# A change to a kernel

A Trainium2 kernel in Tile. Each change is traced through the code before it is run; then its result is given, and at the end why.

## The inputs

From the reference program:

~~~python
D_MODEL = 2048
BATCH = 1
SEQ = 256
DEPTH = 1
CHUNK = 64
N_MEM = 256
D_MIX = D_MODEL
DN_HEAD_DIM = 128
DN_HEADS = (D_MIX // 2) // DN_HEAD_DIM
DN_WIDTH = DN_HEADS * DN_HEAD_DIM
DN_CONV = 4
MLA_NOPE = 128
MLA_ROPE = 64
MLA_V = 128
MLA_HEADS = (D_MIX - DN_WIDTH) // MLA_V
MLA_Q_RANK = 512
MLA_KV_RANK = 256
ROPE_BASE = 10000.0
Q_BLOCK = 128
XA_HEADS = 4
XA_HEAD_DIM = D_MODEL // XA_HEADS
D_FF = ((8 * D_MODEL // 3 + 255) // 256) * 256
FFN_CONV = 3
EPS = 1e-6
kernel_name = "hybrid_deltanet_mla_memxattn_convffn"
~~~

The reference program's inputs, by name, type and shape:

~~~text
x: float32 [1, 256, 2048]
mem: float32 [1, 256, 2048]
positions: int32 [1, 256]
norm_mix: float32 [1, 2048]
w_in: float32 [1, 2048, 4944]
dn_conv: float32 [1, 4, 3072]
dn_a_log: float32 [1, 8]
dn_dt_bias: float32 [1, 8]
dn_out_norm: float32 [1, 128]
mla_q_norm: float32 [1, 512]
mla_w_qb: float32 [1, 512, 1536]
mla_kv_norm: float32 [1, 256]
mla_w_kvb: float32 [1, 256, 2048]
w_out: float32 [1, 2048, 2048]
mem_norm: float32 [2048]
norm_xattn: float32 [1, 2048]
xa_wq: float32 [1, 2048, 2048]
xa_wk: float32 [1, 2048, 2048]
xa_wv: float32 [1, 2048, 2048]
xa_wo: float32 [1, 2048, 2048]
norm_ffn: float32 [1, 2048]
ffn_w_up: float32 [1, 2048, 11264]
ffn_conv: float32 [1, 3, 11264]
ffn_conv_bias: float32 [1, 11264]
ffn_w_down: float32 [1, 5632, 2048]
norm_final: float32 [2048]
~~~

## The kernel

This version passes the check below. Parts that the changes do not touch are left out, as marked.

~~~python
import math
from contextlib import ExitStack
import numpy as np
import concourse.bass as bass
import concourse.tile as tile
from concourse import mybir
F32 = mybir.dt.float32
F32R = mybir.dt.float32r
I32 = mybir.dt.int32
AF = mybir.ActivationFunctionType
ALU = mybir.AluOpType
AX = mybir.AxisListType
PSUM = bass.MemoryType.PSUM
P = 128
T = 256
D = 2048
KC = D // P
DFF = 5632
NF = DFF // P
NH = 8
EPS = 1e-6
NEG = -1e30
LEVELS = (2, 4, 8, 16, 32, 64)
_c = 0
def _take(n):
    global _c
    r = _c
    _c += n
    return r
C_MIX, C_XA, C_FFN, C_FIN, C_MEM = (_take(KC) for _ in range(5))
C_QN, C_KVN = _take(4), _take(2)
C_DNC = _take(24 * 4)
C_FC = _take(88 * 3)
C_FB = _take(88)
C_ON = _take(1)
C_AL, C_DT = _take(1), _take(1)
NSM = _c
# ... lines 38 to 46 stand in the diff
    const = ctx.enter_context(tc.tile_pool(name="const", bufs=1))
    wpool = ctx.enter_context(tc.tile_pool(name="wpool", bufs=4))
    small = ctx.enter_context(tc.tile_pool(name="small", bufs=2))
    abpool = ctx.enter_context(tc.tile_pool(name="abpool", bufs=4))
    pg = ctx.enter_context(tc.tile_pool(name="pg", bufs=3, space=PSUM))
# ... lines 52 to 72 stand in the diff
    def gemm_block(w, nb, x):
        ps = psg()
        for hf in range(2):
            wh, wl = load_w(w[2 * nb + hf])
            for j in range(8):
                k = 8 * hf + j
                kstep(ps, wh[:, j * P:(j + 1) * P], wl[:, j * P:(j + 1) * P], x(k), k == 0, k == KC - 1)
        return ps
    def halves(ps, out):
        t = small.tile([P, T], F32, name="half", tag="half", bufs=3)
        S.copy(t, ps[:, T:2 * T])
        V.tensor_add(out, ps[:, 0:T], t)
    def split(hi, lo, src):
        S.copy(hi, src)
        V.tensor_sub(lo, src, hi.bitcast(F32))
    def split_gain(dst, src, g):
        S.activation(dst[:, 0:T], src, AF.Identity, scale=g)
        V.scalar_tensor_tensor(dst[:, T:2 * T], src, g, dst[:, 0:T].bitcast(F32), ALU.mult, ALU.subtract)
    def accum_sq(acc, src, first):
        if first:
            S.activation(acc, src, AF.Square)
# ... lines 94 to 104 stand in the diff
        ps = psa()
        PE.matmul(ps[:, :T], ones, ssq_acc, start=True, stop=True)
        r = small.tile([P, T], F32, name=nm, tag="rstd", bufs=2)
        S.activation(r, ps[:, :T], AF.Sqrt, scale=1.0 / n, bias=eps)
        V.reciprocal(r, r)
        return r
    u = hl_tile("u")
    with ExitStack() as ph:
        p1 = ph.enter_context(tc.tile_pool(name="p1", bufs=1))
        co = p1.tile([P, NCO], F32, name="co")
        tri = co[:, K_U:K_U + P]
# ... lines 116 to 181 stand in the diff
            nn = mp.tile([P, T], F32, name="nn", tag="m1k", bufs=4)
            cos = mp.tile([P, T], F32, name="cos")
            sin = mp.tile([P, T], F32, name="sin")
            V.tensor_copy(ang, posi)
            V.tensor_scalar(ang, ang, co[:, K_INV:K_INV + 1], None, ALU.mult)
            MAGIC = 1.5 * 2.0 ** 23
            V.tensor_scalar(nn, ang, 1.0 / (2 * math.pi), None, ALU.mult)
            V.tensor_scalar(nn, nn, MAGIC, None, ALU.add)
            V.tensor_scalar(nn, nn, MAGIC, None, ALU.subtract)
            c1 = 6.28125
            c2 = float(np.float32(np.round((2 * math.pi - c1) * 2 ** 20) / 2 ** 20))
            c3 = 2 * math.pi - c1 - c2
            for cc in (c1, c2, c3):
                V.scalar_tensor_tensor(ang, nn, -cc, ang, ALU.mult, ALU.add)
            V.tensor_scalar(ang, ang, 3.1415925, -3.1415925, ALU.min, ALU.max)
            S.activation(sin, ang, AF.Sin)
# ... lines 198 to 205 stand in the diff
            for i in range(4):
                in_block(i, ql[:, i])
# ... lines 208 to 217 stand in the diff
            kpe = mp.tile([P, T], F32, name="kpe")
            def rope(x1, x2, o1, o2, n):
                t = mp.tile([P, T], F32, name="rt", tag="m1k", bufs=4)
                V.tensor_mul(o1[:n], x1[:n], cos[:n])
                V.tensor_mul(t[:n], x2[:n], sin[:n])
                V.tensor_sub(o1[:n], o1[:n], t[:n])
                V.tensor_mul(o2[:n], x2[:n], cos[:n])
                V.tensor_mul(t[:n], x1[:n], sin[:n])
                V.tensor_add(o2[:n], o2[:n], t[:n])
            k1 = mp.tile([P, T], F32, name="k1", tag="ro", bufs=2)
            k2 = mp.tile([P, T], F32, name="k2", tag="ro", bufs=2)
# ... lines 229 to 232 left out
            rb, ra = slice(64, 72), slice(96, 104)
            S.activation(ex[rb], ex[rb], AF.Sigmoid)
            V.tensor_scalar(ex[ra], ex[ra], sm[ra, C_DT:C_DT + 1], None, ALU.add)
            sp = mp.tile([P, T], F32, name="sp", tag="m1k", bufs=4)
            ea = mp.tile([P, 1], F32, name="ea")
            S.activation(sp[ra], ex[ra], AF.Abs)
            S.activation(sp[ra], sp[ra], AF.Exp, scale=-1.0)
            S.activation(sp[ra], sp[ra], AF.Ln, bias=1.0)
            S.activation(ea[ra], sm[ra, C_AL:C_AL + 1], AF.Exp)
            V.scalar_tensor_tensor(ex[ra], ex[ra], 0.0, sp[ra], ALU.max, ALU.add)
            V.tensor_scalar(ex[ra], ex[ra], ea[ra], -1.0, ALU.mult, ALU.mult)
            ps = psa()
# ... lines 245 to 253 stand in the diff
                wh, wl = load_w(a["w_mla"][4 + i])
                for n in range(2):
                    ps = psg()
                    for k in range(4):
                        kstep(ps, wh[:, sl(4 * n + k)], wl[:, sl(4 * n + k)], qlh[:, k], k == 0, k == 3)
                    halves(ps, outs[n])
            for i in range(2):
                x1 = mp.tile([P, T], F32, name="qx1", tag="m1k", bufs=4)
                x2 = mp.tile([P, T], F32, name="qx2", tag="m1k", bufs=4)
                q_tile(i, (x1, x2))
                o1 = mp.tile([P, T], F32, name="o1", tag="ro", bufs=2)
                o2 = mp.tile([P, T], F32, name="o2", tag="ro", bufs=2)
                rope(x1, x2, o1, o2, P)
                for r in range(4):
                    h = 4 * i + r
                    b = 64 * (h % 2)
                    nc.gpsimd.dma_start(qpe[b:b + 32, h // 2, :], o1[32 * r:32 * r + 32])
                    nc.gpsimd.dma_start(qpe[b + 32:b + 64, h // 2, :], o2[32 * r:32 * r + 32])
            SC = float((P + 64) ** -0.5)
# ... lines 273 to 285 stand in the diff
                                 accum_out=st[:, 2 + i:3 + i])
# ... lines 287 to 304 stand in the diff
                    for k in range(2):
                        kstep(ps, wh[:, sl(2 * n + k)], wl[:, sl(2 * n + k)], clh[:, k], k == 0, k == 1)
                    halves(ps, kn[:, n])
                wh, wl = load_w(a["w_mla"][2 + i])
                for t in range(2):
                    ps = psg()
                    for k in range(2):
                        xh, xl = clh[:, k, sl(t)], clh[:, k, T + t * P:T + (t + 1) * P]
                        wk = slice(k * 512, (k + 1) * 512)
                        PE.matmul(ps, xh, wh[:, wk], start=(k == 0), stop=False)
                        PE.matmul(ps, xh, wl[:, wk], start=False, stop=False)
                        PE.matmul(ps, xl, wh[:, wk], start=False, stop=(k == 1))
                    S.copy(vm[:, t], ps)
                for j in range(2):
                    qn = mp.tile([P, 2, T], F32, name="qn", bufs=2)
# ... lines 320 to 328 stand in the diff
        def mm4(ps, lhs, rhs, start=True, stop=True, skip=False):
            for h in range(4):
# ... lines 331 to 453 stand in the diff
        for c in range(8):
            mt = mpl.tile([P, 2, T], F32, name="mt", bufs=2)
            nc.sync.dma_start(mt, a["mem"][:, 2 * c:2 * c + 2, :])
            for j in range(2):
                k = 2 * c + j
                split_gain(mh(k), mt[:, j], sm[:, C_MEM + k:C_MEM + k + 1])
                accum_sq(macc, mt[:, j], k == 0)
        rsm = rstd_row(macc, D, "rsm")
        ps = psa()
        for t in range(2):
            PE.matmul(ps[:, t:t + 1], macc[:, t * P:(t + 1) * P], ones[:, 0:1], start=True, stop=True)
        rmc = small.tile([P, 2], F32, name="rmc")
        S.activation(rmc, ps[:, 0:2], AF.Sqrt, scale=1.0 / D, bias=eps)
# ... lines 467 to 474 stand in the diff
            split_gain(xq(n), hT[:, n], sm[:, C_XA + n:C_XA + n + 1])
            accum_sq(xacc, hT[:, n], n == 0)
        kT = xp.tile([P, KC, T], F32, name="kT")
        vv = xp.tile([P, 2, D], F32, name="vv")
        def normed(ps, r, dst):
            halves(ps, dst)
            V.tensor_mul(dst, dst, r)
        for n in range(KC):
            normed(gemm_block(a["xa_wk"], n, mh), rsm, kT[:, n])
        for n in range(4):
            pss = [psg(), psg()]
            for c in range(8):
                wh, wl = load_w(a["xa_wv"][8 * n + c])
                for j in range(2):
                    k = 2 * c + j
                    wk = slice(j * 512, (j + 1) * 512)
                    for t in range(2):
                        xh, xl = mh(k)[:, t * P:(t + 1) * P], mh(k)[:, T + t * P:T + (t + 1) * P]
                        PE.matmul(pss[t], xh, wh[:, wk], start=(k == 0), stop=False)
                        PE.matmul(pss[t], xh, wl[:, wk], start=False, stop=False)
                        PE.matmul(pss[t], xl, wh[:, wk], start=False, stop=(k == KC - 1))
            for t in range(2):
# ... lines 497 to 508 stand in the diff
            split(kh[:, :, 0:T], kh[:, :, T:2 * T], kT[:, 4 * h:4 * h + 4])
# ... lines 510 to 522 stand in the diff
                V.tensor_scalar(st[:, 0:1], st[:, 0:1], XS, None, ALU.mult)
                S.activation(s, s, AF.Exp, bias=st[:, 0:1], scale=XS, accum_out=st[:, 1:2])
# ... lines 525 to 539 stand in the diff
            add_res(gemm_block(a["xa_wo"], n, xo), n)
        fx = hl_tile("fx")
        facc = small.tile([P, T], F32, name="facc", tag="acc", bufs=2)
        for n in range(KC):
            split_gain(fx(n), hT[:, n], sm[:, C_FFN + n:C_FFN + n + 1])
            accum_sq(facc, hT[:, n], n == 0)
# ... lines 546 to 552 stand in the diff
        for b in ub:
            V.memset(b[:, 0:2], 0.0)
        for f in range(NF):
            ys = []
            for w in range(2):
                ps = gemm_block(a["w_up"], 2 * f + w, fx)
# ... lines 559 to 565 stand in the diff
                for j in (1, 2):
                    V.scalar_tensor_tensor(y, b[:, j:j + T], sm[:, cw + j:cw + j + 1], y, ALU.mult, ALU.add)
                if w == 0:
                    S.activation(y, y, AF.Silu)
                ys.append(y)
            V.tensor_mul(ys[0], ys[0], ys[1])
            split(gk(f)[:, 0:T], gk(f)[:, T:2 * T], ys[0])
        oacc = small.tile([P, T], F32, name="oacc", tag="acc", bufs=2)
        for n in range(KC):
            ps = psg()
            for c in range(6):
                nk = 8 if c < 5 else 4
                o = n * NF * P + c * 1024
                wh, wl = load_w(a["w_down"][n, :, c * 1024:c * 1024 + nk * P], nk * P)
                for j in range(nk):
                    k = 8 * c + j
                    kstep(ps, wh[:, j * P:(j + 1) * P], wl[:, j * P:(j + 1) * P], gk(k), k == 0, k == NF - 1)
            add_res(ps, n)
            accum_sq(oacc, hT[:, n], n == 0)
        rso = rstd_row(oacc, D, "rso")
        for n in range(KC):
            V.scalar_tensor_tensor(hT[:, n], hT[:, n], sm[:, C_FIN + n:C_FIN + n + 1], rso, ALU.mult, ALU.mult)
            if n % 4 == 3:
                nc.sync.dma_start(a["out"][:, n - 3:n + 1, :], hT[:, n - 3:n + 1])
def _feat(v):
    return v.reshape(-1, P).T
def _blocks(w):
    k, n = w.shape
    return np.ascontiguousarray(w.reshape(k // P, P, n // P, P).transpose(2, 1, 0, 3)).reshape(n // P, P, k)
def _halves(w):
# ... lines 596 to 602 stand in the diff
    c[:, K_ID:K_ID + P] = np.eye(P)
    c[:, K_ONE:K_ONE + P] = 1.0
    c[:, K_ET:K_ET + P] = np.where(up, 0.0, NEG)
    def lv(s):
        r, q = i[:, None], i[None, :]
        return (r // (2 * s) == q // (2 * s)) & (r % (2 * s) >= s) & (q % (2 * s) < s)
    c[:, K_M1:K_M1 + P] = -lv(1).T.astype(np.float32)
    for n, s in enumerate(LEVELS):
        c[:, K_LV + n * P:K_LV + (n + 1) * P] = lv(s)
    m = np.zeros((P, 3 * P), np.float32)
    q, k = i[:, None] // 64, np.arange(T)[None, :] // 64
    m[:, 0:P] = np.where(k[:, :P] <= q, 0.0, NEG)
    m[:, P:] = np.where(k <= q + 2, 0.0, NEG)
    c[:, K_MLA:K_MLA + 3 * P] = m
    inv = np.float32(10000.0) ** (-np.arange(0, 64, 2, dtype=np.float32) / np.float32(64))
    c[:, K_INV] = np.tile(inv.astype(np.float32), 4)
    return c
def _layout(i):
    f = {k: np.asarray(v) for k, v in i.items()}
    r = {}
    for n in ("x", "mem"):
        r[n] = np.ascontiguousarray(f[n][0].T.reshape(KC, P, T).transpose(1, 0, 2))
    r["pos"] = np.ascontiguousarray(f["positions"].reshape(T))
    r["co"] = _consts()
    sm = np.zeros((P, NSM), np.float32)
    for c, n in ((C_MIX, "norm_mix"), (C_XA, "norm_xattn"), (C_FFN, "norm_ffn"), (C_FIN, "norm_final"),
                 (C_MEM, "mem_norm"), (C_QN, "mla_q_norm"), (C_KVN, "mla_kv_norm"), (C_FB, "ffn_conv_bias"),
                 (C_ON, "dn_out_norm")):
        v = _feat(f[n].reshape(-1))
        sm[:, c:c + v.shape[1]] = v
    sm[:, C_DNC:C_DNC + 96] = f["dn_conv"][0].T.reshape(24, P, 4).transpose(1, 0, 2).reshape(P, 96)
    sm[:, C_FC:C_FC + 264] = f["ffn_conv"][0].T.reshape(88, P, 3).transpose(1, 0, 2).reshape(P, 264)
    sm[96:104, C_AL] = f["dn_a_log"][0]
    sm[96:104, C_DT] = f["dn_dt_bias"][0]
    r["sm"] = sm
    w = f["w_in"][0]
    z = np.zeros((D, 24), np.float32)
    q, k, v, zz = (w[:, j * 1024:(j + 1) * 1024] for j in range(4))
    cols = [w[:, 4112:4624], w[:, 4624:4880], w[:, 4880:4944], w[:, 4096:4104], z, w[:, 4104:4112], z]
    for h in range(NH):
# ... lines 643 to 647 left out
    kb = _blocks(np.ascontiguousarray(kvb[:, :, 0]).reshape(256, 1024))
    tiles = [kb[4 * j:4 * j + 4].transpose(1, 0, 2).reshape(P, 1024) for j in range(2)]
# ... lines 650 to 682 left out
~~~

## The check

Each version is built for the chip and then run in the instruction-level simulator with its race detector on. The run must end, and the outputs must be finite and agree with the reference within bounds. A version can fail by a data race, a semaphore race, a deadlock, NaN or inf, wrong values, a read of memory that it has not written, or a refusal by the build. The simulator fills memory that was never written with NaN and refuses most reads of bytes that still belong to an earlier tile. Tile gives a tile its slot at its first write; tiles of one tag take their slots in the order in which the code first writes them, while other ready work may be reordered; a deadlock over slots is found when the kernel is built.

## Change 1, to the kernel above

~~~diff
--- before.py
+++ after.py
@@ -38,9 +38,10 @@
 _c = 0
 K_ID, K_ONE, K_U, K_ET, K_M1 = (_take(P) for _ in range(5))
 K_LV = _take(P * len(LEVELS))
-K_MLA = _take(3 * P)
 K_INV = _take(1)
 NCO = _c
+K_MLA = _take(3 * P)
+NCA = _c
 def trunk(ctx, tc, a):
     nc = tc.nc
     V, S, PE = nc.vector, nc.scalar, nc.tensor
@@ -52,21 +53,29 @@
     pa = ctx.enter_context(tc.tile_pool(name="pa", bufs=5, space=PSUM))
     def psg():
         return pg.tile([P, 512], F32, name="psg", tag="psg")
-    def psa():
-        return pa.tile([P, 512], F32, name="psa", tag="psa")
-    def hl_half(nm):
-        return abpool.tile([P, 8, 512], F32R, name=nm, tag="hl")
-    def hl_tile(nm):
-        ts = [hl_half(nm + "0"), hl_half(nm + "1")]
+    def psa(tag="a"):
+        return pa.tile([P, 512], F32, name="ps" + tag, tag=tag, bufs=1 if tag == "c" else 2)
+    def hl_half(nm, pool=abpool):
+        return pool.tile([P, 8, 512], F32R, name=nm, tag="hl")
+    def hl_tile(nm, pool=abpool):
+        ts = [hl_half(nm + "0"), hl_half(nm + "1", pool)]
         return lambda k: ts[k // 8][:, k % 8]
-    def load_w(src, n=1024):
-        raw = wpool.tile([P, 1024], F32, name="raw", tag="raw")
-        nc.sync.dma_start(raw[:, :n], src)
+    def split_w(raw, n, pieces=1):
         wh = wpool.tile([P, 1024], F32R, name="wh", tag="wh")
         wl = wpool.tile([P, 1024], F32R, name="wl", tag="wl")
-        S.copy(wh[:, :n], raw[:, :n])
-        V.tensor_sub(wl[:, :n], raw[:, :n], wh[:, :n].bitcast(F32))
+        m = n // pieces
+        for i in range(pieces):
+            c = slice(i * m, (i + 1) * m)
+            S.copy(wh[:, c], raw[:, c])
+            V.tensor_sub(wl[:, c], raw[:, c], wh[:, c].bitcast(F32))
         return wh, wl
+    def load_w(src, n=1024, pieces=1):
+        raw = wpool.tile([P, 1024], F32, name="raw", tag="raw")
+        m = n // pieces
+        for i in range(pieces):
+            c = slice(i * m, (i + 1) * m)
+            nc.sync.dma_start(raw[:, c], src[:, c])
+        return split_w(raw, n, pieces)
     def kstep(ps, wh, wl, xh2, first, last):
         PE.matmul(ps[:, 0:512], wh, xh2, start=first, stop=last, skip_group_check=True)
         PE.matmul(ps[:, 0:256], wl, xh2[:, 0:256], start=False, stop=last, skip_group_check=True)
@@ -94,11 +103,11 @@
         else:
             sq = small.tile([P, T], F32, name="sq", tag="sq")
             S.activation(sq, src, AF.Square)
-            V.tensor_add(acc, acc, sq)
+            nc.gpsimd.tensor_add(acc, acc, sq)
     cg = const.tile([P, 2 * P], F32, name="cg")
     sm = const.tile([P, NSM], F32, name="sm")
     eps = const.tile([P, 1], F32, name="eps")
-    lnq = const.tile([P, 1], F32, name="lnq")
+    epq = const.tile([P, 1], F32, name="epq")
     ones = cg[:, K_ONE:K_ONE + P]
     idn = cg[:, K_ID:K_ID + P]
     def rstd_row(ssq_acc, n, nm):
@@ -116,66 +125,75 @@
         def bc(c0, n):
             return co[:, c0:c0 + P].unsqueeze(1).to_broadcast([P, n, P])
         acc = small.tile([P, T], F32, name="acc", tag="acc", bufs=2)
-        xpool = tc.tile_pool(name="xpool", bufs=2)
-        xpl = xpool.__enter__()
-        for c in range(4):
-            xt = xpl.tile([P, 4, T], F32, name="xt", tag="xt", bufs=2)
-            nc.sync.dma_start(xt, a["x"][:, 4 * c:4 * c + 4, :])
-            if c == 0:
-                nc.sync.dma_start(sm, a["sm"])
-                V.memset(eps, EPS)
-                V.memset(lnq, math.log(P ** -0.5))
-            for j in range(4):
-                k = 4 * c + j
-                split_gain(u(k), xt[:, j], sm[:, C_MIX + k:C_MIX + k + 1])
-            for j in range(4):
-                accum_sq(acc, xt[:, j], c == 0 and j == 0)
-        nc.sync.dma_start(cg, a["co"][:, 0:2 * P])
-        nc.sync.dma_start(co, a["co"])
-        rs0 = rstd_row(acc, D, "rs0")
-        xpool.__exit__(None, None, None)
+        V.memset(eps, EPS)
+        V.memset(epq, P * EPS * EPS)
+        with tc.tile_pool(name="xpool", bufs=1) as xpl:
+            xt = xpl.tile([P, KC, T], F32, name="xt")
+            nc.sync.dma_start(sm[:, 0:KC], a["sm"][:, 0:KC])
+            raw0 = wpool.tile([P, 1024], F32, name="raw", tag="raw")
+            for c in range(4):
+                nc.sync.dma_start(raw0[:, c * 256:(c + 1) * 256], a["w_in"][0][:, c * 256:(c + 1) * 256])
+                nc.sync.dma_start(xt[:, 2 * c:2 * c + 2], a["x"][:, 2 * c:2 * c + 2, :])
+            w0 = [split_w(raw0, 1024, 4)]
+            nc.sync.dma_start(xt[:, 8:12], a["x"][:, 8:12, :])
+            w0.append(load_w(a["w_in"][1], pieces=2))
+            nc.sync.dma_start(xt[:, 12:16], a["x"][:, 12:16, :])
+            for k in range(KC):
+                split_gain(u(k), xt[:, k], sm[:, C_MIX + k:C_MIX + k + 1])
+            ps0 = psg()
+            for k in range(KC):
+                wh, wl = w0[k // 8]
+                j = k % 8
+                kstep(ps0, wh[:, j * P:(j + 1) * P], wl[:, j * P:(j + 1) * P], u(k), k == 0, k == KC - 1)
+            ps1 = gemm_block(a["w_in"], 1, u)
+            nc.sync.dma_start(cg, a["co"][:, 0:2 * P])
+            nc.sync.dma_start(sm[:, KC:NSM], a["sm"][:, KC:NSM])
+            nc.sync.dma_start(co, a["co"][:, 0:NCO])
+            for k in range(KC):
+                accum_sq(acc, xt[:, k], k == 0)
+            rs0 = rstd_row(acc, D, "rs0")
         def in_block(nb, out):
-            ps = gemm_block(a["w_in"], nb, u)
-            halves(ps, out)
+            halves((ps0, ps1)[nb] if nb < 2 else gemm_block(a["w_in"], nb, u), out)
             V.tensor_mul(out, out, rs0)
-        def rsq_row(src_chunks, n, nm, bias=None):
-            ps = psa()
-            m = len(src_chunks)
-            for i, s in enumerate(src_chunks):
-                sq = small.tile([P, T], F32, name="sq", tag="sq")
-                S.activation(sq, s, AF.Square)
-                PE.matmul(ps[:, :T], ones, sq, start=(i == 0), stop=(i == m - 1))
-            r = p1.tile([P, T], F32, name=nm, tag="rsq", bufs=2)
-            S.activation(r, ps[:, :T], AF.Ln, scale=1.0 / n, bias=eps)
-            if bias is None:
-                S.activation(r, r, AF.Exp, scale=-0.5)
-            else:
-                S.activation(r, r, AF.Exp, scale=-0.5, bias=bias)
-            return r
         ex = p1.tile([P, T], F32, name="ex")
         gbT = p1.tile([P, 2, P], F32, name="gbT")
         cbuf = [p1.tile([P, T + 3], F32, name=f"cbuf{i}") for i in range(2)]
         for b in cbuf:
             V.memset(b[:, 0:3], 0.0)
-        qkvT = {}
+        qkv, lkn = {}, {}
         cnt = [0]
-        def dn_qkv(hd, w):
-            nb = 7 + hd * 3 + w
-            cb = cbuf[cnt[0] % 2]
-            cnt[0] += 1
-            in_block(nb, cb[:, 3:3 + T])
-            t = p1.tile([P, T], F32, name=f"qkv{w}", tag=f"qkv{w}", bufs=NH)
-            ch = C_DNC + (w * NH + hd) * 4
-            S.activation(t, cb[:, 0:T], AF.Copy, scale=sm[:, ch:ch + 1])
-            for j in range(1, 4):
-                V.scalar_tensor_tensor(t, cb[:, j:j + T], sm[:, ch + j:ch + j + 1], t, ALU.mult, ALU.add)
-            S.activation(t, t, AF.Silu)
-            if w < 2:
-                r = rsq_row([t], 1.0, "rqk", bias=lnq if w == 0 else None)
-                V.tensor_mul(t, t, r)
-            qkvT[hd, w] = t
+        def dn_qkv(g):
+            for w in range(3):
+                t = p1.tile([P, 4, T], F32, name=f"qkv{w}", bufs=2)
+                qkv[g, w] = t
+                for i in range(4):
+                    hd = 4 * g + i
+                    cb = cbuf[cnt[0] % 2]
+                    cnt[0] += 1
+                    in_block(7 + hd * 3 + w, cb[:, 3:3 + T])
+                    ch = C_DNC + (w * NH + hd) * 4
+                    S.activation(t[:, i], cb[:, 0:T], AF.Copy, scale=sm[:, ch:ch + 1])
+                    for j in range(1, 4):
+                        V.scalar_tensor_tensor(t[:, i], cb[:, j:j + T], sm[:, ch + j:ch + j + 1], t[:, i],
+                                               ALU.mult, ALU.add)
+                    if (w, i) != (2, 3):
+                        yield
+                S.activation(t, t, AF.Silu)
+            sq = p1.tile([P, 4, T], F32, name="ksq", tag="sq4")
+            S.activation(sq, qkv[g, 1], AF.Square)
+            ps = psg()
+            for t in range(2):
+                for h in range(4):
+                    c = 4 * t + h
+                    PE.matmul(ps[:, c:c + 1], sq[:, h, t * P:(t + 1) * P], ones[:, 0:1], start=True, stop=True)
+            lk = p1.tile([P, 2, 4], F32, name="lk", bufs=2)
+            S.activation(lk, ps[:, 0:8].rearrange("p (t h) -> p t h", t=2), AF.Ln, bias=eps)
+            lkn[g] = lk
+            yield
         with ExitStack() as ms:
             mp = ms.enter_context(tc.tile_pool(name="mla", bufs=1))
+            cm = mp.tile([P, 3 * P], F32, name="cm")
+            nc.sync.dma_start(cm, a["co"][:, K_MLA:K_MLA + 384])
             posi = mp.tile([P, T], I32, name="posi", tag="m1k", bufs=4)
             nc.gpsimd.dma_start(posi, a["pos"].partition_broadcast(P))
             ang = mp.tile([P, T], F32, name="ang", tag="m1k", bufs=4)
@@ -198,8 +216,8 @@
             S.activation(cos, ang, AF.Sin, scale=0.5)
             S.activation(cos, cos, AF.Square)
             V.tensor_scalar(cos, cos, -2.0, 1.0, ALU.mult, ALU.add)
-            ql = mp.tile([P, 4, T], F32, name="ql")
-            cl = mp.tile([P, 2, T], F32, name="cl")
+            ql = mp.tile([P, 4, T], F32, name="ql", tag="kn")
+            cl = mp.tile([P, 2, T], F32, name="cl", tag="vm")
             lath = hl_half("lath")
             qlh, clh = lath[:, 0:4], lath[:, 4:6]
             om = hl_half("om")
@@ -208,10 +226,19 @@
             for i in range(2):
                 in_block(4 + i, cl[:, i])
             in_block(6, ex)
-            for lat, dst, n, cg in ((ql, qlh, 4, C_QN), (cl, clh, 2, C_KVN)):
-                r = rsq_row([lat[:, i] for i in range(n)], n * P, "rlat")
+            ps = psa()
+            for c, lat, n in ((0, ql, 4), (T, cl, 2)):
                 for i in range(n):
-                    V.scalar_tensor_tensor(lat[:, i], lat[:, i], sm[:, cg + i:cg + i + 1], r, ALU.mult, ALU.mult)
+                    sq = small.tile([P, T], F32, name="sq", tag="sq")
+                    S.activation(sq, lat[:, i], AF.Square, scale=(n * P) ** -0.5)
+                    PE.matmul(ps[:, c:c + T], ones, sq, start=(i == 0), stop=(i == n - 1))
+            rl = mp.tile([P, 512], F32, name="rl")
+            S.activation(rl, ps, AF.Ln, bias=eps)
+            S.activation(rl, rl, AF.Exp, scale=-0.5)
+            for c, lat, n, dst, cg in ((0, ql, 4, qlh, C_QN), (T, cl, 2, clh, C_KVN)):
+                for i in range(n):
+                    V.scalar_tensor_tensor(lat[:, i], lat[:, i], sm[:, cg + i:cg + i + 1], rl[:, c:c + T],
+                                           ALU.mult, ALU.mult)
                     split(dst[:, i, 0:T], dst[:, i, T:2 * T], lat[:, i])
             kx2 = mp.tile([P, T], F32, name="kx2", tag="m1k", bufs=4)
             nc.gpsimd.dma_start(kx2[0:32], ex[32:64])
@@ -245,9 +272,9 @@
             for t in range(2):
                 PE.transpose(ps[:, t * P:(t + 1) * P], ex[:, t * P:(t + 1) * P], idn)
             S.copy(gbT, ps[:, 0:2 * P].rearrange("p (t c) -> p t c", t=2))
-            for hd in range(4):
-                for w in range(3):
-                    dn_qkv(hd, w)
+            for _ in dn_qkv(0):
+                pass
+            g1 = dn_qkv(1)
             qpe = mp.tile([P, 4, T], F32, name="qpe")
             sl = lambda j: slice(j * P, (j + 1) * P)
             def q_tile(i, outs):
@@ -273,13 +300,13 @@
             def attend(h, qn, kn, vm):
                 b = 64 * (h % 2)
                 pr = slice(b, b + 64)
-                ps = psa()
+                ps = psa("a")
                 for c0, q0, nk in ((0, 0, P), (P, P, T)):
                     PE.matmul(ps[:, c0:c0 + nk], qn[:, q0:q0 + P], kn[:, 0:nk], start=True, stop=False)
                     PE.matmul(ps[:, c0:c0 + nk], qpe[pr, h // 2, q0:q0 + P], kpe[pr, 0:nk], start=False, stop=True)
-                s = mp.tile([P, 3 * P], F32, name="s", tag="s", bufs=3)
+                s = mp.tile([P, 3 * P], F32, name="s", tag="s", bufs=2)
                 st = mp.tile([P, 4], F32, name="st", tag="st", bufs=3)
-                V.scalar_tensor_tensor(s, ps[:, 0:384], SC, co[:, K_MLA:K_MLA + 384], ALU.mult, ALU.add)
+                V.scalar_tensor_tensor(s, ps[:, 0:384], SC, cm, ALU.mult, ALU.add)
                 for i, (c0, nk) in enumerate(((0, P), (P, T))):
                     V.tensor_reduce(st[:, i:i + 1], s[:, c0:c0 + nk], AX.X, ALU.max, negate=True)
                     S.activation(s[:, c0:c0 + nk], s[:, c0:c0 + nk], AF.Exp, bias=st[:, i:i + 1],
@@ -287,18 +314,18 @@
                 V.reciprocal(st[:, 2:4], st[:, 2:4])
                 for i, (c0, nk) in enumerate(((0, P), (P, T))):
                     V.tensor_scalar(s[:, c0:c0 + nk], s[:, c0:c0 + nk], st[:, 2 + i:3 + i], None, ALU.mult)
-                pt = psa()
+                pt = psa("c")
                 for j in range(3):
                     PE.transpose(pt[:, sl(j)], s[:, sl(j)], idn)
                 pT = mp.tile([P, 3 * P], F32, name="pT", tag="pT", bufs=2)
                 S.copy(pT, pt[:, 0:384])
-                po = psa()
+                po = psa("b")
                 PE.matmul(po[:, 0:T], vm[:, 0], pT[:, 0:T], start=True, stop=False, skip_group_check=True)
                 PE.matmul(po[:, P:T], vm[:, 1], pT[:, T:3 * P], start=False, stop=True, skip_group_check=True)
                 split(om[:, h, 0:T], om[:, h, T:2 * T], po[:, 0:T])
             for i in range(2):
-                kn = mp.tile([P, 4, T], F32, name="kn")
-                vm = mp.tile([P, 2, 512], F32, name="vm")
+                kn = mp.tile([P, 4, T], F32, name="kn", tag="kn")
+                vm = mp.tile([P, 2, 512], F32, name="vm", tag="vm")
                 wh, wl = load_w(a["w_mla"][i])
                 for n in range(4):
                     ps = psg()
@@ -320,9 +347,7 @@
                     q_tile(2 + 2 * i + j, (qn[:, 0], qn[:, 1]))
                     for n in range(2):
                         attend(4 * i + 2 * j + n, qn[:, n], kn[:, 2 * j + n], vm[:, :, sl(2 * j + n)])
-            for hd in range(4, NH):
-                for w in range(3):
-                    dn_qkv(hd, w)
+                        next(g1, None)
         dp = ph.enter_context(tc.tile_pool(name="dn", bufs=1))
         def per4(ps):
             return ps.rearrange("p (h c) -> p h c", h=4)
@@ -331,123 +356,173 @@
                 PE.matmul(ps[:, h * P:(h + 1) * P], lhs(h), rhs(h), start=start, stop=stop, skip_group_check=skip)
         gc = dp.tile([P, 2, NH], F32, name="gc")
         ngc = dp.tile([P, 2, NH], F32, name="ngc")
-        nbe = dp.tile([P, NH], F32, name="nbe")
         ps = psa()
         for t in range(2):
             PE.matmul(ps[:, t * NH:(t + 1) * NH], tri, gbT[:, t, 96:104], start=True, stop=True)
         S.copy(gc, ps[:, 0:2 * NH].rearrange("p (t h) -> p t h", t=2))
         S.mul(ngc, gc, -1.0)
-        S.activation(nbe, gc[:, 1], AF.Exp)
-        V.scalar_tensor_tensor(nbe, nbe, -1.0, gbT[:, 1, 64:72], ALU.mult, ALU.mult)
-        for g in range(2):
+        ofs = {}
+        def delta(g):
             hs = [4 * g + i for i in range(4)]
-            Tt, At, bv = {}, {}, {}
-            kdc = qd = None
+            qT, kT, vT = (qkv[g, w] for w in range(3))
+            g4 = slice(4 * g, 4 * g + 4)
+            nb = dp.tile([P, 2, 4], F32, name="nb", bufs=2)
+            bk = dp.tile([P, 2, 4], F32, name="bk", bufs=2)
+            nbe = dp.tile([P, 4], F32, name="nbe", bufs=2)
+            V.scalar_tensor_tensor(nb, lkn[g], -0.5, ngc[:, :, g4], ALU.mult, ALU.add)
+            S.activation(bk, lkn[g], AF.Exp, scale=-0.5)
+            V.tensor_mul(bk, bk, gbT[:, :, 64 + 4 * g:68 + 4 * g])
+            S.activation(nbe, gc[:, 1, g4], AF.Exp)
+            V.scalar_tensor_tensor(nbe, nbe, -1.0, bk[:, 1], ALU.mult, ALU.mult)
+            tks = [slice(0, P), slice(P, T)]
+            ch = "ab"
+            et, kb, dd, at, tt, bv = ([None, None] for _ in range(6))
             for t in range(2):
-                tk = slice(t * P, (t + 1) * P)
-                gr = psa()
+                gr = psa(ch[t])
                 mm4(gr, lambda h: gbT[:, t, 96 + hs[h]:97 + hs[h]].to_broadcast([P, P]), lambda h: tri)
-                et = dp.tile([P, 4, P], F32, name="et", tag="et", bufs=2)
-                V.tensor_add(et, per4(gr), bc(K_ET, 4))
-                for h in range(4):
-                    S.activation(et[:, h], et[:, h], AF.Exp, bias=ngc[:, t, hs[h]:hs[h] + 1])
+                et[t] = dp.tile([P, 4, P], F32, name="et", tag="et", bufs=2)
+                V.tensor_add(et[t], per4(gr), bc(K_ET, 4))
                 if t == 0:
                     kdc = dp.tile([P, 4], F32, name="kdc", tag="kdc", bufs=2)
-                    V.tensor_add(kdc, per4(gr)[:, :, P - 1], ngc[:, 0, 4 * g:4 * g + 4])
+                    V.tensor_add(kdc, per4(gr)[:, :, P - 1], nb[:, 0])
                     S.activation(kdc, kdc, AF.Exp)
-                    s1d = dp.tile([P, 4], F32, name="s1d", tag="s1d", bufs=2)
                 else:
                     qd = dp.tile([P, 4, P], F32, name="qd", tag="qd", bufs=1)
                     S.activation(qd, per4(gr), AF.Exp)
+                    V.tensor_mul(qd, qd, qT[:, :, P:T])
+                for h in range(4):
+                    S.activation(et[t][:, h], et[t][:, h], AF.Exp, bias=nb[:, t, h:h + 1])
+                br = psa(ch[t])
+                mm4(br, lambda h: bk[:, t, h:h + 1].to_broadcast([P, P]), lambda h: idn)
+                kb[t] = dp.tile([P, 4, P], F32, name="kb", tag="bv", bufs=2)
+                V.tensor_mul(kb[t], per4(br), kT[:, :, tks[t]])
+            for t in range(2):
+                pm = psa(ch[t])
+                mm4(pm, lambda h: kT[:, h, tks[t]], lambda h: kb[t][:, h])
+                pq = psa(ch[t])
+                mm4(pq, lambda h: kT[:, h, tks[t]], lambda h: qT[:, h, tks[t]])
+                dd[t] = dp.tile([P, 4, P], F32, name="dd", tag="dd", bufs=2)
+                V.tensor_mul(dd[t], per4(pm), et[t])
+                at[t] = dp.tile([P, 4, P], F32, name="at", tag="at", bufs=2)
+                V.tensor_mul(at[t], per4(pq), et[t])
+                tt[t] = dp.tile([P, 4, P], F32, name="tt", tag="tt", bufs=2)
+                V.tensor_mul(tt[t], dd[t], bc(K_M1, 4))
+                V.tensor_add(tt[t], tt[t], bc(K_ID, 4))
+            for li in range(len(LEVELS)):
+                xx, yy = [None, None], [None, None]
+                for t in range(2):
+                    px = psa(ch[t])
                     for h in range(4):
-                        V.tensor_mul(qd[:, h], qd[:, h], qkvT[hs[h], 0][:, tk])
-                br = psa()
-                mm4(br, lambda h: gbT[:, t, 64 + hs[h]:65 + hs[h]].to_broadcast([P, P]), lambda h: idn)
-                kb = dp.tile([P, 4, P], F32, name="kb", tag="kb", bufs=1)
-                for h in range(4):
-                    V.tensor_mul(kb[:, h], br[:, h * P:(h + 1) * P], qkvT[hs[h], 1][:, tk])
-                pm = psa()
-                mm4(pm, lambda h: qkvT[hs[h], 1][:, tk], lambda h: kb[:, h])
-                pq = psa()
-                mm4(pq, lambda h: qkvT[hs[h], 1][:, tk], lambda h: qkvT[hs[h], 0][:, tk])
-                dd = dp.tile([P, 4, P], F32, name="dd", tag="dd", bufs=2)
-                V.tensor_mul(dd, per4(pm), et)
-                at = dp.tile([P, 4, P], F32, name="at", tag="at", bufs=2)
-                V.tensor_mul(at, per4(pq), et)
-                At[t] = at
-                tt = dp.tile([P, 4, P], F32, name="tt", tag="tt", bufs=2)
-                V.tensor_mul(tt, dd, bc(K_M1, 4))
-                V.tensor_add(tt, tt, bc(K_ID, 4))
-                for li in range(len(LEVELS)):
-                    px = psa()
+                        PE.transpose(px[:, h * P:(h + 1) * P], tt[t][:, h], idn)
+                    xx[t] = dp.tile([P, 4, P], F32, name="xx", tag="xx", bufs=2)
+                    S.copy(xx[t], per4(px))
+                for t in range(2):
+                    py = psa(ch[t])
+                    mm4(py, lambda h: dd[t][:, h], lambda h: xx[t][:, h])
+                    yy[t] = dp.tile([P, 4, P], F32, name="yy", tag="yy", bufs=2)
+                    V.tensor_mul(yy[t], per4(py), bc(K_LV + li * P, 4))
+                for t in range(2):
+                    pz = psa(ch[t])
+                    mm4(pz, lambda h: yy[t][:, h], lambda h: tt[t][:, h])
+                    V.tensor_sub(tt[t], tt[t], per4(pz))
+                if li == 1:
+                    for t in range(2):
+                        pv = psa("c")
+                        for h in range(4):
+                            PE.transpose(pv[:, h * P:(h + 1) * P], vT[:, h, tks[t]], idn)
+                        bv[t] = dp.tile([P, 4, P], F32, name="bv", tag="bv", bufs=2)
+                        for h in range(4):
+                            S.activation(bv[t][:, h], pv[:, h * P:(h + 1) * P], AF.Copy,
+                                         scale=gbT[:, t, 64 + hs[h]:65 + hs[h]])
+                    pk = psa("c")
                     for h in range(4):
-                        PE.transpose(px[:, h * P:(h + 1) * P], tt[:, h], idn)
-                    xx = dp.tile([P, 4, P], F32, name="xx", tag="xx", bufs=2)
-                    S.copy(xx, per4(px))
-                    py = psa()
-                    mm4(py, lambda h: dd[:, h], lambda h: xx[:, h])
-                    yy = dp.tile([P, 4, P], F32, name="yy", tag="yy", bufs=2)
-                    V.tensor_mul(yy, per4(py), bc(K_LV + li * P, 4))
-                    pz = psa()
-                    mm4(pz, lambda h: yy[:, h], lambda h: tt[:, h])
-                    V.tensor_sub(tt, tt, per4(pz))
-                Tt[t] = tt
-                pv = psa()
-                for h in range(4):
-                    PE.transpose(pv[:, h * P:(h + 1) * P], qkvT[hs[h], 2][:, tk], idn)
-                b_ = dp.tile([P, 4, P], F32, name="bv", tag="bv", bufs=2)
-                for h in range(4):
-                    S.activation(b_[:, h], pv[:, h * P:(h + 1) * P], AF.Copy, scale=gbT[:, t, 64 + hs[h]:65 + hs[h]])
-                bv[t] = b_
-            pk = psa()
-            for h in range(4):
-                PE.transpose(pk[:, h * P:(h + 1) * P], qkvT[hs[h], 1][:, 0:P], idn)
-            kd = dp.tile([P, 4, P], F32, name="kd", tag="kb", bufs=1)
-            for h in range(4):
-                S.activation(kd[:, h], pk[:, h * P:(h + 1) * P], AF.Copy, scale=kdc[:, h:h + 1])
-            vn = {}
-            pv = psa()
-            mm4(pv, lambda h: Tt[0][:, h], lambda h: bv[0][:, h])
+                        PE.transpose(pk[:, h * P:(h + 1) * P], kT[:, h, 0:P], idn)
+                    kd = dp.tile([P, 4, P], F32, name="kd", tag="et", bufs=2)
+                    for h in range(4):
+                        S.activation(kd[:, h], pk[:, h * P:(h + 1) * P], AF.Copy, scale=kdc[:, h:h + 1])
+            vn = [None, None]
+            pv = psa("a")
+            mm4(pv, lambda h: tt[0][:, h], lambda h: bv[0][:, h])
             vn[0] = dp.tile([P, 4, P], F32, name="vn", tag="xx", bufs=2)
             S.copy(vn[0], per4(pv))
-            s1p = psa()
+            s1p = psa("b")
             mm4(s1p, lambda h: kd[:, h], lambda h: vn[0][:, h])
             s1 = dp.tile([P, 4, P], F32, name="s1", tag="yy", bufs=2)
             S.copy(s1, per4(s1p))
-            pk = psa()
-            mm4(pk, lambda h: qkvT[hs[h], 1][:, P:T], lambda h: s1[:, h])
+            pk = psa("c")
+            mm4(pk, lambda h: kT[:, h, P:T], lambda h: s1[:, h])
             for h in range(4):
-                V.scalar_tensor_tensor(bv[1][:, h], pk[:, h * P:(h + 1) * P], nbe[:, hs[h]:hs[h] + 1], bv[1][:, h],
+                V.scalar_tensor_tensor(bv[1][:, h], pk[:, h * P:(h + 1) * P], nbe[:, h:h + 1], bv[1][:, h],
                                        ALU.mult, ALU.add)
-            pv = psa()
-            mm4(pv, lambda h: Tt[1][:, h], lambda h: bv[1][:, h])
+            pv = psa("c")
+            mm4(pv, lambda h: tt[1][:, h], lambda h: bv[1][:, h])
             vn[1] = dp.tile([P, 4, P], F32, name="vn", tag="xx", bufs=2)
             S.copy(vn[1], per4(pv))
-            for h in range(4):
-                po = psa()
-                PE.matmul(po[:, 0:P], vn[0][:, h], At[0][:, h], start=True, stop=True)
-                PE.matmul(po[:, P:T], s1[:, h], qd[:, h], start=True, stop=False)
-                PE.matmul(po[:, P:T], vn[1][:, h], At[1][:, h], start=False, stop=True)
-                hd = hs[h]
-                qkvT[hd, 3] = dp.tile([P, T], F32, name="of", tag="of", bufs=NH)
-                r = rsq_row([po[:, 0:T]], P, "ro")
-                V.tensor_mul(qkvT[hd, 3], po[:, 0:T], r)
+            qs = p1.tile([P, 4, T], F32, name="qsq", tag="sq4")
+            S.activation(qs, qT, AF.Square, scale=(P * EPS) ** 0.5)
+            pn = psa("c")
+            for t in range(2):
+                for h in range(4):
+                    PE.matmul(pn[:, 4 * t + h:4 * t + h + 1], qs[:, h, tks[t]], ones[:, 0:1], start=True, stop=True)
+            on = dp.tile([P, 2, 4], F32, name="on", bufs=2)
+            for t in range(2):
+                po = psa(ch[t])
+                if t == 0:
+                    mm4(po, lambda h: at[0][:, h], lambda h: vn[0][:, h])
+                else:
+                    for h in range(4):
+                        c = slice(h * P, (h + 1) * P)
+                        PE.matmul(po[:, c], qd[:, h], s1[:, h], start=True, stop=False)
+                        PE.matmul(po[:, c], at[1][:, h], vn[1][:, h], start=False, stop=True)
+                sq = dp.tile([P, 4, P], F32, name="osq", tag="yy", bufs=2)
+                for h in range(4):
+                    S.activation(sq[:, h], po[:, h * P:(h + 1) * P], AF.Square, scale=P ** -0.5,
+                                 accum_out=on[:, t, h:h + 1])
+                V.tensor_add(on[:, t], on[:, t], pn[:, 4 * t:4 * t + 4])
+                S.activation(on[:, t], on[:, t], AF.Ln, bias=epq)
+                S.activation(on[:, t], on[:, t], AF.Exp, scale=-0.5)
+                ot = dp.tile([P, 4, P], F32, name="ot", tag="dd", bufs=2)
+                for h in range(4):
+                    V.tensor_scalar(ot[:, h], po[:, h * P:(h + 1) * P], on[:, t, h:h + 1], None, ALU.mult)
+                pf = psa(ch[t])
+                for h in range(4):
+                    PE.transpose(pf[:, h * P:(h + 1) * P], ot[:, h], idn)
+                if t == 0:
+                    of = dp.tile([P, 4, T], F32, name="of", bufs=2)
+                    ofs[g] = of
+                S.copy(of[:, :, tks[t]], per4(pf))
+        delta(0)
+        for _ in g1:
+            pass
         od = hl_half("od")
-        for hd in range(NH):
-            z = p1.tile([P, T], F32, name="z", tag="z", bufs=2)
-            in_block(31 + hd, z)
+        def gate(g):
+            z = p1.tile([P, 4, T], F32, name="z", bufs=1)
+            for i in range(4):
+                in_block(31 + 4 * g + i, z[:, i])
             S.activation(z, z, AF.Silu)
-            V.scalar_tensor_tensor(z, qkvT[hd, 3], sm[:, C_ON:C_ON + 1], z, ALU.mult, ALU.mult)
-            split(od[:, hd, 0:T], od[:, hd, T:2 * T], z)
-    hpool = ctx.enter_context(tc.tile_pool(name="hpool", bufs=1))
-    hT = hpool.tile([P, KC, T], F32, name="hT")
-    def add_res(ps, n):
-        V.tensor_add(hT[:, n], hT[:, n], ps[:, T:2 * T])
-        V.tensor_add(hT[:, n], hT[:, n], ps[:, 0:T])
-    for c in range(4):
-        nc.sync.dma_start(hT[:, 4 * c:4 * c + 4, :], a["x"][:, 4 * c:4 * c + 4, :])
+            for i in range(4):
+                V.scalar_tensor_tensor(z[:, i], ofs[g][:, i], sm[:, C_ON:C_ON + 1], z[:, i], ALU.mult, ALU.mult)
+            split(od[:, 4 * g:4 * g + 4, 0:T], od[:, 4 * g:4 * g + 4, T:2 * T], z)
+        gate(0)
+        delta(1)
+        gate(1)
+        hT = abpool.tile([P, KC, T], F32, name="hT", tag="hl")
+        for c in range(4):
+            nc.sync.dma_start(hT[:, 4 * c:4 * c + 4, :], a["x"][:, 4 * c:4 * c + 4, :])
+        def add_res(ps, n):
+            V.tensor_add(hT[:, n], hT[:, n], ps[:, T:2 * T])
+            V.tensor_add(hT[:, n], hT[:, n], ps[:, 0:T])
+        def out_half(hf, src):
+            for n in range(KC):
+                wh, wl = load_w(a["w_out"][2 * n + hf])
+                ps = psg()
+                for j in range(8):
+                    kstep(ps, wh[:, j * P:(j + 1) * P], wl[:, j * P:(j + 1) * P], src[:, j], j == 0, j == 7)
+                add_res(ps, n)
+        out_half(0, om)
+    x2pool = ctx.enter_context(tc.tile_pool(name="x2pool", bufs=1))
     with ExitStack() as ph:
-        mh = hl_tile("mh")
+        mh = hl_tile("mh", x2pool)
         mpool = tc.tile_pool(name="mpool", bufs=2)
         mpl = mpool.__enter__()
         macc = small.tile([P, T], F32, name="macc", tag="acc", bufs=2)
@@ -467,8 +542,7 @@
         V.reciprocal(rmc, rmc)
         mpool.__exit__(None, None, None)
         xp = ph.enter_context(tc.tile_pool(name="xp", bufs=1))
-        for n in range(KC):
-            add_res(gemm_block(a["w_out"], n, lambda k: om[:, k] if k < 8 else od[:, k - 8]), n)
+        out_half(1, od)
         xq = hl_tile("xq")
         xacc = small.tile([P, T], F32, name="xacc", tag="acc", bufs=2)
         for n in range(KC):
@@ -497,12 +571,12 @@
                 cs = slice(n * 512, (n + 1) * 512)
                 V.tensor_scalar(vv[:, t, cs], pss[t], rmc[:, t:t + 1], None, ALU.mult)
         rsx = rstd_row(xacc, D, "rsx")
-        xo = hl_tile("xo")
+        xo = hl_tile("xo", x2pool)
         XS = float(512 ** -0.5)
         for h in range(4):
             qh = xp.tile([P, 4, 512], F32R, name="qh", bufs=1)
             for i in range(4):
-                q = small.tile([P, T], F32, name="q", tag="tf", bufs=2)
+                q = xp.tile([P, T], F32, name="q", tag="tf", bufs=2)
                 normed(gemm_block(a["xa_wq"], 4 * h + i, xq), rsx, q)
                 split(qh[:, i, 0:T], qh[:, i, T:2 * T], q)
             kh = xp.tile([P, 4, 512], F32R, name="kh", bufs=1)
@@ -510,13 +584,13 @@
             vh = xp.tile([P, 2, 2, 512], F32R, name="vh", bufs=1)
             split(vh[:, :, 0], vh[:, :, 1], vv[:, :, h * 512:(h + 1) * 512])
             pT = xp.tile([P, 2, 512], F32R, name="pTx", bufs=1)
-            tp = [psa(), psa()]
+            tp = psa("c")
             for t in range(2):
                 ps = psa()
                 for i in range(4):
                     kstep(ps, qh[:, i, t * P:(t + 1) * P], qh[:, i, T + t * P:T + (t + 1) * P], kh[:, i],
                           i == 0, i == 3)
-                s = small.tile([P, T], F32, name="sx", tag="tf", bufs=2)
+                s = xp.tile([P, T], F32, name="sx", bufs=2)
                 st = small.tile([P, 2], F32, name="stx", tag="stx", bufs=2)
                 halves(ps, s)
                 V.tensor_reduce(st[:, 0:1], s, AX.X, ALU.max, negate=True)
@@ -525,15 +599,15 @@
                 V.reciprocal(st[:, 1:2], st[:, 1:2])
                 V.tensor_scalar(s, s, st[:, 1:2], None, ALU.mult)
                 for m in range(2):
-                    PE.transpose(tp[m][:, t * P:(t + 1) * P], s[:, m * P:(m + 1) * P], idn)
+                    PE.transpose(tp[:, m * T + t * P:m * T + (t + 1) * P], s[:, m * P:(m + 1) * P], idn)
             for m in range(2):
-                split(pT[:, m, 0:T], pT[:, m, T:2 * T], tp[m][:, 0:T])
+                split(pT[:, m, 0:T], pT[:, m, T:2 * T], tp[:, m * T:(m + 1) * T])
             for i in range(4):
-                ps = psa()
+                ps = psa("b")
                 cs = slice(i * P, (i + 1) * P)
                 for m in range(2):
                     kstep(ps, vh[:, m, 0, cs], vh[:, m, 1, cs], pT[:, m], m == 0, m == 1)
-                t_ = small.tile([P, T], F32, name="xt_", tag="tf", bufs=2)
+                t_ = xp.tile([P, T], F32, name="xt_", bufs=2)
                 halves(ps, t_)
                 split(xo(4 * h + i)[:, 0:T], xo(4 * h + i)[:, T:2 * T], t_)
         for n in range(KC):
@@ -546,7 +620,7 @@
     with ExitStack() as ph:
         fp = ph.enter_context(tc.tile_pool(name="fp", bufs=1))
         rsf = rstd_row(facc, D, "rsf")
-        ga = hl_tile("ga")
+        ga = hl_tile("ga", x2pool)
         gb = fp.tile([P, NF - KC, 512], F32R, name="gb")
         gk = lambda k: ga(k) if k < KC else gb[:, k - KC]
         ub = [fp.tile([P, T + 2], F32, name=f"ub{i}") for i in range(2)]
@@ -559,7 +633,7 @@
                 b = ub[w]
                 halves(ps, b[:, 2:2 + T])
                 V.tensor_mul(b[:, 2:2 + T], b[:, 2:2 + T], rsf)
-                y = small.tile([P, T], F32, name=f"y{w}", tag=("half" if w else "tf"), bufs=3 if w else 2)
+                y = fp.tile([P, T], F32, name=f"y{w}", bufs=1)
                 cw = C_FC + (w * NF + f) * 3
                 cb = C_FB + w * NF + f
                 S.activation(y, b[:, 0:T], AF.Identity, scale=sm[:, cw:cw + 1], bias=sm[:, cb:cb + 1])
@@ -596,7 +670,7 @@
     n, p, k = w.shape
     return np.ascontiguousarray(w.reshape(n, p, k // 1024, 1024).transpose(0, 2, 1, 3)).reshape(-1, p, 1024)
 def _consts():
-    c = np.zeros((P, NCO), np.float32)
+    c = np.zeros((P, NCA), np.float32)
     i = np.arange(P)
     up = (i[:, None] <= i[None, :])
     c[:, K_U:K_U + P] = up
~~~

### Trace

**1. The hunks.**
- Constants: K_MLA moves behind NCO, and the DRAM width is NCA.
- Helpers: pool `pa` gets tags a, b and c. `hl_tile` can take its second half from another pool. `load_w` is cut into pieces.
- `accum_sq` adds on GpSimd. `epq` replaces `lnq`.
- Start: one `xt`, blocks 0 and 1 computed early, `sm` loaded in two parts. `dn_qkv` becomes a generator.
- MLA: `cm`, joint latent norm `rl`, `ql`/`cl` in tags kn/vm, `s` with 2 buffers.
- Delta: both token tiles interleaved, q and k left unnormalised, output token-major. Gates per four heads, `hT` in tag hl, `out_half`, `x2pool`.
- Cross attention and FFN: one `tp` bank, temporaries moved to `xp`/`fp`.

**2. Constants.** K_ID to K_M1 take 640 columns, K_LV 768, K_INV 1, so NCO = 1409. K_MLA is 1409..1792 and NCA = 1793. `co` loads `[:, 0:NCO]`, and `cm` loads the 384 mask columns itself. `_consts` allocates NCA before writing K_MLA. The lines declaring the DRAM tensor are left out. `sm[:, 0:KC]` holds exactly C_MIX, the only gains read before the second load in code order.

**3. PSUM.** pg has 3 banks; tags a 2, b 2, c 1: 8 in all. Can `ps0` and `ps1` starve pg? `in_block(0)` and `in_block(1)` only need to copy them out, and a third bank remains for block 2. In delta, `pm` and `pq` fill both slots of their tag; each is evacuated by `dd` and `at` before `px`. `po` stays live while `pf` takes the second slot. Tag c runs pv, pv, pk, pk, pv, pn, each read before the next first write. `pn` is held through both output trips, and no other c tile is requested there. No cycle.

**4. Groups sharing a bank.** Would `start` destroy partial sums in the latent bank? ql occupies columns 0..255 and closes at i=3; cl then starts at 256. A start clears bits, not data, as the Trainium skill's PSUM page states, and MATMULs keep program order. For t=1, `po` closes head 0 (`qd·s1`, then `at·vn`) before head 1 starts. The single-column norms each start and stop alone, and only columns 0..7 are read.

**5. Tag hl, four 16 KiB slots.** First writes: u0, u1, lath, om. `od` is written in `gate(0)`, after the last `qlh`/`clh` read, so it takes lath's slot. `hT` (16·256·4 = 16384 bytes, the same size) comes after `gate(1)`, the last reader of u. mh0 takes the other u slot, mh1 goes to x2pool. xq0 and xq1 follow `out_half(1, od)` and take om and od. xo0 takes mh0's slot after `xa_wv`; xo1 takes mh1's. fx takes the two xq slots, ga0 takes xo0's and ga1 xo1's. Each request finds a tile whose last read stands earlier in the code.

**6. Generator.** `dn_qkv` yields 4+4+3+1 = 12 times. Eight `next(g1, None)` calls reach w=1, i=3; the Silu of k runs on resumption. `delta(0)` needs only group 0, which was exhausted. `for _ in g1` finishes before `gate(0)` and `delta(1)`. Tag sq4 goes ksq0, qsq0, ksq1, qsq1 with one slot, each dead before the next. Its buffers lie in p1 and small, so the closed mla pool is not touched.

**7. Delta slots.** Tag et: et0, et1, kd; `kd` is written at li=1, after `dd` and `at` have read et. Tag bv: kb0, kb1 die at `pm`, then bv0, bv1. Tag xx ends with vn0, vn1. Tag yy: s1, osq0, osq1; s1's last read is the t=1 `po` matmul, which precedes osq1's first write. Tag dd: dd is last read by `py` at li=5, before `ot`. Nothing circular.

**8. Algebra of k.** `lk` = ln(Σk²+eps), column 4t+h, matching `[P, 2, 4]`. `nb` = −½lk − gc puts r_k on the row partition of `et`. `bk` = r_k·beta scales the column through `kb`. Thus `dd` carries both norms, while `at` and `kdc` carry only the row's. `nbe` = −exp(gc)·bk supplies the norm for raw k·s1. These match the removed normalised forms. The largest added exponent is −½ln(1e-6) ≈ 6.9, so no overflow arises there.

**9. Algebra of q.** The dropped factor is c = P^-½/√(Σq²+eps). The output norm then needs eps/c² = P·EPS·Σq² + P·EPS². `qs` squares with scale (P·EPS)^½, and `epq` is `P * EPS * EPS`. Square with scale P^-½ and `accum_out` gives the mean over the 128 value features. The operands are `at` [j,i] and `vn` [j,d], so output partitions are tokens, matching `on`; `pf` transposes back to feature-major for `ofs`. Is `pn` filled before use? Both t columns are written before the output loop.

**10. Space, in bytes.** abpool 65536, wpool 49152, small about 9344, const about 3264: 127296.
- p1: co 5664, ex and gbT 2048, cbuf 2112, qkv 24576, sq4 4096, lk 64, z 4096 = 42656.
- dn: seven tags of 4096, qd 2048, of 8192, small tiles 448 = 39360. Total 209312.
- mla's visible tiles come to about 35.5 KB, less than dn.
- Cross attention: x2pool 16384; xp: kT and vv 32768, qh, kh, vh 24576, pTx 4096, temporaries 6144. Total 211264.
- FFN: 143680 + 57344 + 2112 + 2048 = 205184.

The Trainium skill's SBUF page gives about 208 KiB usable. The tightest phase leaves about 1,600 bytes; it fits, narrowly.

**11. Engine legality.** `nc.gpsimd.tensor_add(acc, acc, sq)` has three SBUF operands; every accumulator is a `small` tile, and the GPSIMD page forbids PSUM. Its later adds touch the same partitions, hence the same cores, and Tile adds the waits between them. `on + pn` has one PSUM input on VectorE. `split(od[:, 4g:4g+4, ...], z)` matches [128,4,256].

**12. Remaining uses.** `ql`/`cl` share slots with `kn`/`vm`: the splits into lath read ql and cl before the first kn write. `out_half` uses `w_out[2n+hf]` with k 0..7 from om and 8..15 from od, as before, and both halves add into `hT`. `tp` columns m·256+t·128 are disjoint and fill 512; the splits read `m*T:(m+1)*T`. `lnq` and `rsq_row` have no user in the printed lines. `y0`/`y1` with one slot each are consumed by the product and split of the same f.

**13. Weighing.** No fault was found. The riskiest new access is `hT` and mh0 reusing u's slots, closed by `gate(1)` standing before `hT = abpool.tile(...)`. Remaining doubts are the margin of about 1,600 bytes and the unprinted DRAM declaration. The forecast is a pass.

Verdict before the run: it passes the check (chance of passing: 87 in 100).

### Result

The version passed the check.

## Why change 1 passed

A near version deadlocked:

~~~text
DeadlockException: Deadlock detected!
Tile kh_6734 (needed by I-6735, InstTensorCopy from kernel.py::95) is waiting for a slot of tag 'kh' (without tag= or offset=, a tile's tag is its name) of pool 'xp' (bufs=1); all of that tag's slots are held by kh_6426.
Tile vh_6737 (needed by I-6738, InstTensorCopy from kernel.py::95) is waiting for a slot of tag 'vh' (without tag= or offset=, a tile's tag is its name) of pool 'xp' (bufs=1); all of that tag's slots are held by vh_6429.
Tile psa_6456 (needed by I-6457, InstMatmult from kernel.py::80) is waiting for a slot of tag 'a' of pool 'pa' (bufs=2); all of that tag's slots are held by psa_6433, psa_6434.
[cut]
~~~

From that version to this one:

~~~diff
--- before.py
+++ after.py
@@ -585,5 +585,5 @@
             split(vh[:, :, 0], vh[:, :, 1], vv[:, :, h * 512:(h + 1) * 512])
             pT = xp.tile([P, 2, 512], F32R, name="pTx", bufs=1)
-            tp = [psa(), psa()]
+            tp = psa("c")
             for t in range(2):
                 ps = psa()
@@ -600,9 +600,9 @@
                 V.tensor_scalar(s, s, st[:, 1:2], None, ALU.mult)
                 for m in range(2):
-                    PE.transpose(tp[m][:, t * P:(t + 1) * P], s[:, m * P:(m + 1) * P], idn)
+                    PE.transpose(tp[:, m * T + t * P:m * T + (t + 1) * P], s[:, m * P:(m + 1) * P], idn)
             for m in range(2):
-                split(pT[:, m, 0:T], pT[:, m, T:2 * T], tp[m][:, 0:T])
+                split(pT[:, m, 0:T], pT[:, m, T:2 * T], tp[:, m * T:(m + 1) * T])
             for i in range(4):
-                ps = psa()
+                ps = psa("b")
                 cs = slice(i * P, (i + 1) * P)
                 for m in range(2):
~~~

The easiest place to break is the cross-attention head. Both softmax blocks transpose into `tp`, and `tp` stays live until the `split(pT...)` after the t loop.

Near version: `psa()` defaults to tag a, two slots. Trip t=0 writes its score bank `ps`, then both `tp` tiles by transposes. Once `ps` is read by `halves`, the two `tp` tiles hold both a slots. Trip t=1 needs a third for its scores, but the splits that free `tp` wait for t=1's own transposes.

The message fits: `psa_6456` waits on a, "held by psa_6433, psa_6434". The two holders have consecutive numbers, as the two calls in `tp = [psa(), psa()]` would give, so they are the `tp` pair; `psa_6456`, first written by a matmul, is the t=1 score bank. The `kh` and `vh` waits are likely the next head behind this one.

Now `tp = psa("c")` is one [P, 512] bank from c, written at `m * T + t * P`: columns 0 to 511, four disjoint 128-column blocks. Scores keep both a slots, and nothing else in the loop asks for c. The move of the output bank to b is not what cures it: those banks come after the splits (not run alone).

The original kernel had the two-tile `tp` too, but its single tag had `bufs=5`. The deciding rule: a slot is taken at first write, as the check states, and held until the tile's last access, here the reads of `tp` by the splits.

On a chip. No chip run of this version is shown, and a pass in the simulator leaves that open.

The trace in hindsight. Step 3 should have decided it, but its slot walk covers pg and delta and never reaches the cross-attention head. Step 12 checks `tp` only for columns and readers, not for how long it holds its bank beside `ps`, and step 13 names `hT` as riskiest. The outcome was reached without closing the live hazard.

Step 6 is false in "Its buffers lie in p1 and small": `in_block` also takes `raw`, `wh`, `wl` from wpool and banks from pg; the conclusion about the closed pool stands.

The byte sums recount correctly, 211264 with about 1,600 left. The pass settles that margin for the build and the unprinted DRAM declaration that step 2 left open.

To carry over. When one PSUM tag is split into smaller ones, count for every loop the tiles held across trips plus those each trip newly writes and holds together, and compare with that tag's slots, in the untouched phases that use the default tag as well.
